# Hybrid step: gated linear recurrence, gated convolution, projections with Strassen products

A Trainium2 kernel in Tile, and a series of changes to it. Each change is traced through the code, then its result is given.

The kernel normalises and transposes the prompt, forms seven operand sets in high and low parts, and runs the projections by `w_in`, all but head 0's first pair, as `strassen` pairs of seven products on the tensor engine. `strassen` is a generator: each pair has 14 trips (7 products, 2 chunks), and evacuations are queued in `later` and run by `flush()` in following trips. `weave` interleaves its trips with the steps of another generator: first `later_sets`, then `hgrn(m)` for each head, which builds the scores `A` level by level and the states, and then `sample_steps` for the eight samples. SBUF tiles share slots by tag with the counts in `BUFS` (1 where a tag is not listed), and PSUM banks come from `ga`, `gb` (2 each) and `h` (4). Accesses to a tile are ordered by tracked dependencies, and a slot passes on when all accesses of its tile are done.

## The kernel

This version passes the check below. Parts that the changes do not touch are left out, as marked.

~~~python
from contextlib import ExitStack
import concourse.bass as bass
import concourse.tile as tile
from concourse import mybir
from concourse.masks import make_identity
from concourse._compat import with_exitstack
F32 = mybir.dt.float32
F32R = mybir.dt.float32r
I32 = mybir.dt.int32
U8 = mybir.dt.uint8
AF = mybir.ActivationFunctionType
ALU = mybir.AluOpType
EPS = 1e-6
HL = 524
HY = 516
NX = 2 * HL
NY = 2 * HY
def cap(t, off, dims):
    a = t[:]
    return bass.AP(a.tensor, a.offset + off, ap=[list(a.ap[0])] + [list(d) for d in dims])
@with_exitstack
def hybrid_step(ctx: ExitStack, tc: tile.TileContext,
# ... lines 23 to 27 left out
    const = ctx.enter_context(tc.tile_pool(name="const", bufs=1))
    sb = ctx.enter_context(tc.tile_pool(name="sb", bufs=1))
    kept = ctx.enter_context(tc.tile_pool(name="kept", bufs=1, space=bass.MemoryType.DRAM))
    psg = ctx.enter_context(tc.tile_pool(name="psg", bufs=2, space=bass.MemoryType.PSUM))
    psh = ctx.enter_context(tc.tile_pool(name="psh", bufs=4, space=bass.MemoryType.PSUM))
    xp = x_prompt[0]
    xs = x_sample.rearrange("b s d -> (b s) d")
    def abank():
        return psg.tile([128, 512], F32, name="ga", tag="ga")
    def bbank():
        return psg.tile([128, 512], F32, name="gb", tag="gb")
    def hbank():
        return psh.tile([128, 512], F32, name="h", tag="h")
    BUFS = {"x": 2, "zs": 2, "w": 3, "wq": 5, "sm": 2, "cs": 2, "sc": 2, "st": 5}
    def slot(tag, n=NX, dt=F32):
        return sb.tile([128, n], dt, name=tag, tag=tag, bufs=BUFS.get(tag, 1))
    ident = const.tile([128, 128], F32, name="ident")
    make_identity(nc, ident)
    ones_r = const.tile([128, 128], F32R, name="ones_r")
# ... lines 47 to 50 left out
    half = const.tile([128, 8], F32, name="half")
    pool.memset(half, -0.5)
    smpv = const.tile([128, 8, 4, 8], F32, name="smpv")
    smpz = const.tile([128, 64], F32, name="smpz")
    cx = const.tile([128, 272], F32, name="cx")
    def rsqrt(out, ms):
        rows, n = ms.shape[0], ms.shape[1]
        pool.tensor_scalar(out=out, in0=ms, scalar1=EPS, scalar2=None, op0=ALU.add)
        pool.tensor_tensor(out=out, in0=out, in1=half[0:rows, 0:n], op=ALU.pow)
    def small(n):
        return slot("st", n)
    def split(src, hi, lo, eng=None):
        act.copy(hi, src)
        (eng or vec).tensor_tensor(out=lo, in0=src, in1=hi.bitcast(F32), op=ALU.subtract)
    def load_quarter(src, kk):
        raw = slot("wq", HL)[:, 0:512]
        sync.dma_start(raw.rearrange("p (k c) -> p k c", k=4),
                       src[512 * kk:512 * kk + 512].rearrange("(k p) c -> p k c", p=128))
        return raw
    def weight(src, hi="w", lo="w", eng=None, places=None):
        raws = [load_quarter(src, kk) for kk in range(2)]
        hi, lo = places or (slot(hi, 1024, F32R), slot(lo, 1024, F32R))
# ... lines 73 to 75 left out
    def sec_of(sec, m):
        c0 = 1024 * sec + 128 * m
        return w_in[0][:, c0:c0 + 128]
    def mm3(pt, wh, wl, xh, xl, first, last, onto=False):
        pe.matmul(pt, wh, xh, start=first, stop=False, skip_group_check=onto)
        pe.matmul(pt, wh, xl, start=False, stop=False, skip_group_check=onto)
        pe.matmul(pt, wl, xh, start=False, stop=last, skip_group_check=onto)
    def factor(j):
        return slot(f"s{j}h", 4 * HL, F32R), slot(f"s{j}l", 4 * HL, F32R)
    def at(b, k):
        return tuple(p[:, HL * k:HL * k + HL] for p in b)
    def whole(h, l, out):
        pool.tensor_tensor(out=out, in0=h.bitcast(F32), in1=l.bitcast(F32), op=ALU.add)
    def drain(g):
        for _ in g:
            pass
    def weave(main, n_main, side, weights):
        total, due, k = float(sum(weights)), 0.0, 0
        for i in range(n_main):
            next(main, None)
            while k < len(weights) and due + 0.5 * weights[k] <= (i + 1) * total / n_main:
                due += weights[k]
                k += 1
                next(side, None)
        drain(side)
    def chunks_of(n):
        return (0, 256), (256, n - 256)
    CH_Y = tuple((h, c0, n) for h in range(2) for c0, n in chunks_of(HY))
# ... lines 104 to 106 left out
    NT = ("u", "a", "s", "ee", "kt", "v", "x", "zs")
    norm = {}
    rows_of = const.tile([128, 4], I32, name="rows_of")
    pool.iota(rows_of, pattern=[[256, 4]], base=255, channel_multiplier=-1)
    wpre, scratch = slot("x", 1024), slot("zs", 1024)
    def load_chunk(c):
        xt = norm[c] = slot(NT[c], 1024)
        if c % 2:
            pool.indirect_dma_start(xt[:, 0:1024], None, xp,
                                    bass.IndirectOffsetOnAxis(ap=rows_of[:, c // 2:c // 2 + 1], axis=0))
        else:
            sync.dma_start(xt[:, 0:1024], xp[128 * c:128 * c + 128, :])
    scale = {}
    def square(c, rows=128):
        ms, rs = small(1), small(1)
        act.activation(out=scratch[0:rows], in_=norm[c][0:rows, 0:1024], func=AF.Square, scale=1.0 / 32.0,
                       accum_out=ms[0:rows])
        rsqrt(rs[0:rows], ms[0:rows])
        scale[c] = rs
    def normalise(c, rows=128):
        xt = norm[c][0:rows, 0:1024]
        vec.scalar_tensor_tensor(out=xt, in0=xt, scalar=scale[c][0:rows, 0:1], in1=wpre[0:rows],
                                 op0=ALU.mult, op1=ALU.mult)
    turned_ = {}
    def turn(c, kk):
        pt = turned_[c, kk] = hbank()
        for k in range(4):
            pe.transpose(pt[:, 128 * k:128 * k + 128], norm[c][:, 512 * kk + 128 * k:512 * kk + 128 * k + 128], ident)
    def turn_high(c, kk, to):
        here = [[HL, 4], [1, 128]]
        act.copy(cap(to[0], 128 * (c // 2), here), cap(turned_[c, kk], 0, [[128, 4], [1, 128]]))
    def turn_low(c, kk, to):
        here = [[HL, 4], [1, 128]]
        vec.tensor_tensor(out=cap(to[1], 128 * (c // 2), here), in0=cap(turned_.pop((c, kk)), 0, [[128, 4], [1, 128]]),
                          in1=cap(to[0], 128 * (c // 2), here).bitcast(F32), op=ALU.subtract)
    def turns(c):
        for kk in range(2):
            turn(c, kk)
    def highs(c):
        for kk in range(2):
            turn_high(c, kk, ((b11, b12), (b21, b22))[kk][c % 2])
    def lows(c):
        for kk in range(2):
            turn_low(c, kk, ((b11, b12), (b21, b22))[kk][c % 2])
    def block(c, kk):
        return norm[c][:, 512 * kk:512 * kk + 512]
    def less(out, a, b, eng):
        eng.tensor_tensor(out=out, in0=a, in1=b, op=ALU.subtract)
    def sums12(i):
        c = 2 * i
        less(block(c + 1, 0), block(c + 1, 0), block(c, 0), vec)
        less(block(c + 1, 1), block(c + 1, 1), block(c + 1, 0), vec)
    def sums34(i):
        c = 2 * i
        less(block(c, 0), block(c + 1, 1), block(c, 0), pool)
        less(block(c, 1), block(c, 1), block(c + 1, 1), pool)
    def load_small():
        xt = norm["s"] = slot("k", 1024)
        sync.dma_start(xt[0:16, 0:1024], meta_tokens)
        sync.dma_start(xt[16:24, 0:1024], xs)
    def turn_small():
        pts = [hbank(), hbank()]
# ... lines 169 to 172 left out
        B = slot("cs", 192)
        for kk, pt in enumerate(pts):
            act.copy(cap(B, 96 * kk, [[12, 4], [48, 2], [1, 4]]), cap(pt, 16, [[24, 4], [4, 2], [1, 4]]))
            act.copy(cap(B, 96 * kk + 4, [[12, 4], [48, 2], [1, 8]]), cap(pt, 15, [[24, 4], [-8, 2], [-1, 8]]))
        return [B[:, 48 * i:48 * i + 48] for i in range(4)]
    def small_parts(src, to):
        here = [[HL, 4], [1, 12]]
        split(src.rearrange("p (k c) -> p k c", k=4), cap(to[0], 512, here), cap(to[1], 512, here))
    def comp(t, base, blocks, b, B):
        return cap(t, base, [[2 * B, blocks], [b, 2], [1, B]])
    tiles = [{} for _ in range(8)]
    vd = [kept.tile([8, 128], F32, name=f"vd{m}", tag=f"vd{m}") for m in range(8)]
    later = []
    def flush():
        todo, later[:] = later[:], []
        for f in todo:
            f()
    def of_head(m, t, h, c0, n):
        if t not in tiles[m]:
            tiles[m][t] = slot(t)
        return tiles[m][t][:, HL * h + c0:HL * h + c0 + n]
    def added(pt, s, out=None):
        if s is None:
            return pt
        out = s if out is None else out
        vec.tensor_tensor(out=out, in0=pt, in1=s, op=ALU.add)
        return out
    def sigmoid(y, n, out=None):
        sg = slot("cs", HL - 256)[:, 0:n] if out is None else out
        act.activation(out=sg, in_=y, func=AF.Sigmoid)
        return sg
    def silu(y, n, use):
        def first():
            sg = sigmoid(y, n)
            later.append(lambda: use(sg))
        later.append(first)
    def i_out(m, h, c0, n, pt, s):
        out = of_head(m, "it", h, c0, n)
        if s is None:
            act.copy(out, pt)
        else:
            added(pt, s, out)
    def f_out(m, h, c0, n, pt, s):
        out = of_head(m, "f", h, c0, n)
        y = added(pt, s, out)
        def gate():
            sigmoid(y, n, out)
            act.activation(out=out, in_=out, func=AF.Identity, scale=omlb[:, m:m + 1], bias=lb[:, m:m + 1])
        later.append(gate)
    def q_out(m, h, c0, n, pt, s):
        out = of_head(m, "x", h, c0, n)
        y = added(pt, s)
        silu(y, n, lambda sg: vec.tensor_tensor(out=out, in0=y, in1=sg, op=ALU.mult))
    def z_out(m, h, c0, n, pt, s):
        out = of_head(m, "zs", h, c0, n)
        y = added(pt, s)
        silu(y, n, lambda sg: vec.scalar_tensor_tensor(out=out, in0=y, scalar=hnorm, in1=sg, op0=ALU.mult, op1=ALU.mult))
    W_HG = [2.6, 1.7, 1.7, 1.8, 1.4, 1.2, 1.9, 1.7, 1.9] + [2.2, 1.3] * 5 + [1.2, 1.2] + [0.6, 0.8, 0.8, 0.8, 1.9, 1.9, 1.2, 1.2, 0.8, 1.2, 1.2]
    def hgrn(m):
        X, F, iT, ZS = (tiles[m][t] for t in ("x", "f", "it", "zs"))
        K = slot("k")
        act.activation(out=K, in_=F, func=AF.Copy, scale=-1.0, bias=1.0)
        V = slot("v", 1024)
        def turned(src, to, g):
            pt = hbank()
            for j in range(4):
                c0 = HL * g + 128 * j
                pe.transpose(pt[:, 128 * j:128 * j + 128], src[:, c0:c0 + 128], ident)
            act.copy(to[:, 512 * g:512 * g + 512], pt)
        for g in range(2):
            turned(iT, V, g)
        ex = slot("ex", 24)
        pool.tensor_copy(cap(ex, 0, [[12, 2], [1, 12]]), cap(iT, 512, [[HL, 2], [1, 12]]))
        yield
        both = [[HL, 2], [1, 512]]
        kms = slot("u", 1024)
        vec.tensor_tensor(out=cap(kms, 0, [[512, 2], [1, 512]]), in0=cap(K, 0, both), in1=cap(X, 0, both), op=ALU.mult)
        yield
        dh, dl = slot("kt", 1024, F32R), slot("s", 1024, F32R)
        act.copy(dh[:, 0:1024], kms[:, 0:1024])
        vec.tensor_tensor(out=cap(X, 0, both), in0=cap(X, 0, both), in1=cap(F, 0, both), op=ALU.mult)
        yield
        vec.tensor_tensor(out=dl[:, 0:1024], in0=kms[:, 0:1024], in1=dh[:, 0:1024].bitcast(F32), op=ALU.subtract)
        pt = hbank()
        pe.transpose(pt[0:24, 0:128], ex, ident)
        vms = slot("vms", 128)
        act.copy(vms[0:24], pt[0:24, 0:128])
        sync.dma_start(vd[m][0:4], vms[0:4])
        sync.dma_start(vd[m][4:8], vms[12:16])
        for i, t in enumerate((F, X, ZS)):
            pool.tensor_copy(cap(smpv, 32 * m + 8 * i, [[4, 2], [1, 4]]), cap(t, 512, [[HL, 2], [1, 4]]))
        yield
        vec.tensor_tensor(out=comp(kms, 0, 256, 1, 1), in0=comp(K, 0, 256, HL + 1, 1), in1=comp(X, 1, 256, HL - 1, 1),
                          op=ALU.mult)
        parts = slot("ee", 1024, F32R)
        ph, pl = parts[:, 0:512], parts[:, 512:1024]
        act.copy(ph, kms[:, 0:512])
        yield
        vec.tensor_tensor(out=pl, in0=kms[:, 0:512], in1=ph.bitcast(F32), op=ALU.subtract)
        A = slot("a", 1024)
        pts = [hbank(), hbank()]
        for g, pt in enumerate(pts):
            pe.matmul(pt, ones_r, dh[:, 512 * g:512 * g + 512], start=True, stop=False)
            pe.matmul(pt, ones_r, dl[:, 512 * g:512 * g + 512], start=False, stop=True)
        yield
        for g, pt in enumerate(pts):
            vec.tensor_tensor(out=cap(A, 512 * g, [[128, 4], [1, 128]]), in0=cap(pt, 0, [[128, 4], [1, 128]]),
                              in1=cap(ident, 0, [[0, 4], [1, 128]]), op=ALU.mult)
        got = hbank()
        pe.matmul(got, ones_r, ph, start=True, stop=False)
        pe.matmul(got, ones_r, pl, start=False, stop=True)
        yield
        def meta_keys():
# ... lines 286 to 301 left out
        def place_scores(l, pt):
            B = 1 << l
            nb = 512 // (2 * B)
            if l < 5:
                vec.copy_predicated(comp(A, B, nb, 512 - B, B),
                                    bass.AP(masks[:].tensor, masks[:].offset + 512 * l,
                                            ap=[list(masks[:].ap[0]), [2 * B, nb], [B, 2], [1, B]]),
                                    comp(pt, 0, nb, B, B))
                return
            for r in range(128 // B):
                ps, cols = slice(B * r, B * r + B), [[128, 4], [1, B]]
                off, base = B * (r - r % 2), (512 if r % 2 else B)
                part = lambda t, o: bass.AP(t.tensor, t.offset + o, ap=[list(t.ap[0])] + cols)
                act.copy(part(A[ps], base + off), part(pt[ps], B * r))
        eb, eo = F, 0
        for l in range(7):
            B = 1 << l
            nb = 512 // (2 * B)
            hb = 512 // B if l else HL
            kc = comp(K, 0, nb, HL + B, B)
            xc = comp(X, B, nb, HL - B, B)
            last = got
            if l:
                got = hbank()
                for j in range(4):
                    pe.matmul(got[:, 128 * j:128 * j + 128], kms[:, ko + 128 * j:ko + 128 * j + 128],
                              comp(X, 128 * j + B, nb // 4, HL - B, B), start=True, stop=True)
            vec.tensor_tensor(out=kc, in0=kc, in1=cap(eb, eo + 1, [[2, nb], [hb - 1, 2], [0, B]]), op=ALU.mult)
            if l:
                place_scores(l - 1, last)
            yield
            if l < 6:
                ko = 512 * ((l + 1) % 2)
                act.copy(comp(kms, ko, nb // 2, 2 * B, 2 * B), comp(K, 0, nb // 2, HL + 2 * B, 2 * B))
            vec.tensor_tensor(out=xc, in0=xc, in1=cap(eb, eo, [[2, nb], [hb + 1, 2], [0, B]]), op=ALU.mult)
            no = 1024 - 1024 // B
            vec.tensor_tensor(out=cap(ee, no, [[nb, 2], [1, nb]]), in0=cap(eb, eo, [[hb, 2], [2, nb]]),
                              in1=cap(eb, eo + 1, [[hb, 2], [2, nb]]), op=ALU.mult)
            eb, eo = ee, no
            if l == 0:
                meta_keys()
# ... lines 343 to 348 left out
            if l == 6:
                pt = hbank()
                pe.matmul(pt[:, 0:128], kmt, vms[0:24], start=True, stop=True)
                act.copy(S0, pt[:, 0:128])
            yield
        KT = slot("kt", 1024)
        place_scores(6, got)
        yield
        turned(K, KT, 0)
        yield
        turned(K, KT, 1)
        yield
        S = slot("s", 1024)
        prev = S0
        states = [prev]
        onb = slot("u", 1024)
        def new_states(g):
            pt = hbank()
            for j in range(4):
                t = 4 * g + j
                i = 4 * (t % 2) + t // 2
                pe.matmul(pt[:, 128 * j:128 * j + 128], KT[:, 128 * i:128 * i + 128], V[:, 128 * i:128 * i + 128],
                          start=True, stop=True)
            return pt
        def chain(g, pt):
# ... lines 374 to 382 left out
        def read_half(g):
            pt = hbank()
            for j in range(4):
                t = 4 * g + j
                c = 512 * (t % 2) + 128 * (t // 2)
                o = pt[:, 128 * j:128 * j + 128]
                pe.matmul(o, A[:, c:c + 128], V[:, c:c + 128], start=True, stop=False)
                cx_ = HL * (t % 2) + 128 * (t // 2)
                pe.matmul(o, X[:, cx_:cx_ + 128], states[t], start=False, stop=True)
            ms = small(4)
            for j in range(4):
                act.activation(out=onb[:, 512 * g + 128 * j:512 * g + 128 * j + 128],
                               in_=pt[:, 128 * j:128 * j + 128], func=AF.Square,
                               scale=128.0 ** -0.5, accum_out=ms[:, j:j + 1])
            rs = small(4)
            rsqrt(rs, ms)
            return pt, rs
        def scaled(g, pt, rs):
            vec.tensor_tensor(out=cap(onb, 512 * g, [[128, 4], [1, 128]]), in0=cap(pt, 0, [[128, 4], [1, 128]]),
                              in1=cap(rs, 0, [[1, 4], [0, 128]]), op=ALU.mult)
        def back(g):
            pt = hbank()
            for j in range(4):
                pe.transpose(pt[:, 128 * j:128 * j + 128], onb[:, 512 * g + 128 * j:512 * g + 128 * j + 128], ident)
            return pt
        def gated(g, pt):
            z = cap(ZS, 256 * g, [[128, 2], [HL, 2], [1, 128]])
            vec.tensor_tensor(out=z, in0=cap(pt, 0, [[256, 2], [128, 2], [1, 128]]), in1=z, op=ALU.mult)
        p0 = new_states(0)
# ... lines 412 to 417 left out
        yield
        sync.dma_start(hgrn_p_out[0, 0, m], S[:, 896:1024])
        scaled(0, *r0)
        r1 = read_half(1)
        yield
        scaled(1, *r1)
        yield
        b0 = back(0)
        yield
        gated(0, b0)
        b1 = back(1)
        yield
        gated(1, b1)
        for h in range(2):
            sync.dma_start(oz_d[m][:, HY * h:HY * h + HY], ZS[:, HL * h:HL * h + HY])
        yield
    def spilled(name):
        return [kept.tile([128, NY], F32, name=f"{name}{m}", tag=f"{name}{m}") for m in range(8)]
    oz_d, ob_d, ga_d, gb_d = (spilled(n) for n in ("oz", "ob", "ga", "gb"))
    def strassen(pairs, tail):
        raws, sums, ops = {}, {}, {}
        def after(j, c, c0, n, o, of_c, held, evac, end):
            cols = slice(c0, c0 + n)
            if j in (0, 2, 4):
                act.copy(held[j][:, cols], o)
            if j == 1:
                evac(0, 0, c0, n, o, held[0][:, cols])
            if j == 4:
                later.append(lambda: evac(1, 1, c0, n, of_c[:, 0:n], held[4][:, cols]))
            if j == 5:
                evac(1, 0, c0, n, o, None)
            if j == 6:
                evac(0, 1, c0, n, o, held[2][:, cols])
                if c:
                    end()
        def load(p, r, kk):
            if p < len(pairs):
                raws[p, r, kk] = load_quarter(pairs[p][0][r], kk)
        def add(p):
            if p < len(pairs):
                a11, a21, a22 = raws[p, 0, 0], raws[p, 1, 0], raws[p, 1, 1]
                s2, s3 = sums[p] = [slot("sm", 512)[:, 0:512] for _ in range(2)]
                pool.tensor_tensor(out=s3, in0=a11, in1=a21, op=ALU.subtract)
                pool.tensor_tensor(out=a21, in0=a21, in1=a22, op=ALU.add)
                pool.tensor_tensor(out=s2, in0=a21, in1=a11, op=ALU.subtract)
        def source(i):
            p, j = divmod(i, 7)
            s2, s3 = sums.get(p, (None, None))
            if j == 6:
                return s2
            return (raws[p, 0, 0], raws[p, 0, 1], s2, raws[p, 1, 0], s3, raws[p, 1, 1])[j] if j != 2 else s2
        def high(i):
            if i < 7 * len(pairs):
                w = ops[i] = slot("w", 1024, F32R)
                act.copy(w[:, 0:512], source(i))
        def low(i):
            p, j = divmod(i, 7)
            if i < 7 * len(pairs):
                w = ops[i]
                (pool if j in pairs[p][2] else vec).tensor_tensor(
                    out=w[:, 512:1024], in0=source(i), in1=w[:, 0:512].bitcast(F32), op=ALU.subtract)
                if j == 2:
                    s2 = sums[p][0]
                    pool.tensor_tensor(out=s2, in0=raws[p, 0, 1], in1=s2, op=ALU.subtract)
        for r, kk in ((0, 0), (0, 1), (1, 0), (1, 1)):
            load(0, r, kk)
        for i in range(2):
            high(i)
            low(i)
        add(0)
        yield
        for p, (_, chunks, _, evac, end) in enumerate(pairs):
            spare = p % 2 and p >= FREE_H
            pa, pb = [hbank() if spare else abank() for _ in range(2)], [bbank(), bbank()]
            held = {}
            for j in range(7):
                i = 7 * p + j
                if j == 0:
                    load(p + 1, 0, 0)
                    load(p + 1, 0, 1)
                if j in (1, 2):
                    load(p + 1, 1, j - 1)
                if j == 3:
                    pc = [bbank(), bbank()]
                w = ops.pop(i)
                dst = (pa, pb, pa, pc, pa, pa, pc)[j] if j > 2 else (pa, pb, pa)[j]
                onto = j in (2, 4, 5, 6)
                if j in (0, 2, 4):
                    held[j] = slot("sc", HL)
                for c, ((c0, n), pt) in enumerate(zip(chunks, dst)):
                    o = pt[:, 0:n]
                    for k in range(4):
                        xh, xl = at(factors[j], k)
                        mm3(o, w[:, 128 * k:128 * k + 128], w[:, 512 + 128 * k:640 + 128 * k],
                            xh[:, c0:c0 + n], xl[:, c0:c0 + n], k == 0 and not onto, k == 3, onto)
                    flush()
                    (low if c else high)(i + 2)
                    if j == 4 and c:
                        add(p + 1)
                    later.append(lambda a=(j, c, c0, n, o, pc[c] if j > 2 else None, held, evac, end): after(*a))
                    if c and p == len(pairs) - 1 and j in tail:
                        tail[j]()
                    yield
        while later:
            flush()
    def head_pairs(m):
        def pair(secs, outs, n):
            return (tuple(sec_of(x, m) for x in secs), chunks_of(n), () if m else (1, 3, 5),
                    lambda r, h, c0, w, pt, s: outs[r](m, h, c0, w, pt, s), lambda: None)
        return [pair((2, 1), (i_out, f_out), HL), pair((0, 3), (q_out, z_out), HY)]
    NEW = 128
    conv = {}
    def u_pair(m):
        got = []
        def u_out(h, c0, n, a):
            C, U = got
            b = C[:, HL * h + c0:HL * h + c0 + n]
            eng = pool if h else vec
            j = c0 // 128
            cols = lambda v, o, dims: bass.AP(v.tensor, v.offset + o, ap=[list(v.ap[0])] + dims)
            eng.tensor_tensor(out=cap(U, (520 if h else 2) + 130 * j, [[130, 2], [1, 128]]),
                              in0=cols(a, 0, [[128, 2], [1, 128]]), in1=cols(b, 0, [[128, 2], [1, 128]]), op=ALU.mult)
            if n > 256:
                eng.tensor_tensor(out=U[:, 1040 + 6 * h:1046 + 6 * h], in0=a[:, 256:262], in1=b[:, 256:262], op=ALU.mult)
        def evac(r, h, c0, n, pt, s):
            if not got:
                got.extend((slot("it"), slot("x", 1052)))
            C = got[0]
            if r == h:
                vec.tensor_tensor(out=C[:, HL * h + c0:HL * h + c0 + n], in0=pt, in1=s, op=ALU.add)
            elif s is None:
                u_out(h, c0, n, pt)
            else:
                vec.tensor_tensor(out=s, in0=pt, in1=s, op=ALU.add)
                u_out(h, c0, n, s)
        def end():
            U = got[1]
            smp = [[6, 2], [1, 4]]
            pool.tensor_copy(U[:, 0:2], cap(U, 1045, [[-1, 2]]))
            pool.tensor_copy(cap(U, 130, [[130, 3], [1, 2]]), cap(U, 521, [[130, 3], [-1, 2]]))
            pool.tensor_copy(cap(U, 648, [[130, 4], [1, 2]]), cap(U, 129, [[130, 4], [-1, 2]]))
            pool.tensor_copy(cap(cx, NEW + 18 * m, [[1, 2]]), cap(U, 911, [[-1, 2]]))
            pool.tensor_copy(cap(cx, NEW + 18 * m + 2, [[2, 8]]), cap(cx, 16 * m + 1, [[2, 8]]))
            pool.tensor_copy(cap(cx, NEW + 18 * m + 3, [[8, 2], [2, 4]]), cap(U, 1040, smp))
            T = conv[m] = slot("zs", NY)
            def taps(h):
                d4 = [[130, 4], [1, 128]]
                o4 = cap(T, HY * h, [[128, 4], [1, 128]])
                sh = (520 + 2, 520 + 1, 520) if h else (0, 1, 2)
                act.activation(out=o4, in_=cap(U, sh[0], d4), func=AF.Copy, scale=tap(0, m))
                for j in (1, 2):
                    vec.scalar_tensor_tensor(out=o4, in0=cap(U, sh[j], d4), scalar=tap(j, m), in1=o4,
                                             op0=ALU.mult, op1=ALU.add)
            def sample_taps():
                ts = cap(T, 512, [[HY, 2], [1, 4]])
                past = lambda r: cap(cx, 16 * m + r, [[8, 2], [2, 4]])
                vec.tensor_scalar(out=ts, in0=past(0), scalar1=tap(0, m), scalar2=None, op0=ALU.mult)
                vec.scalar_tensor_tensor(out=ts, in0=past(1), scalar=tap(1, m), in1=ts, op0=ALU.mult, op1=ALU.add)
                vec.scalar_tensor_tensor(out=ts, in0=cap(U, 1040, smp), scalar=tap(2, m), in1=ts,
                                         op0=ALU.mult, op1=ALU.add)
            later.append(lambda: (taps(0), later.append(lambda: (taps(1), sample_taps()))))
        return (sec_of(5, m), sec_of(6, m)), chunks_of(518), (), evac, end
    def b_pair(m):
        def evac(r, h, c0, n, pt, s):
            t = conv[m][:, HY * h + c0:HY * h + c0 + n]
            y = added(pt, s)
            if r == 0:
                vec.tensor_tensor(out=t, in0=t, in1=y, op=ALU.mult)
            else:
                def rest(sg):
                    vec.tensor_tensor(out=sg, in0=y, in1=sg, op=ALU.mult)
                    vec.tensor_tensor(out=t, in0=t, in1=sg, op=ALU.mult)
                silu(y, n, rest)
        def end():
            later.append(lambda: later.append(lambda: later.append(
                lambda: sync.dma_start(ob_d[m], conv[m][:, 0:NY]))))
        return (sec_of(4, m), sec_of(7, m)), chunks_of(HY), (), evac, end
    def gate_pair(sec, m, dst):
        def evac(r, h, c0, n, pt, s):
            y = added(pt, s)
            def gate():
                out = slot("cs", HL - 256)[:, 0:n] if s is None else s
                sigmoid(y, n, out)
                sync.dma_start(dst[m + r][:, HY * h + c0:HY * h + c0 + n], out)
            later.append(gate)
        return (sec_of(sec, m), sec_of(sec, m + 1)), chunks_of(HY), (), evac, lambda: None
    def context_out():
        for g in range(2):
            pt = hbank()
            for j in range(4):
                c = NEW + 18 * (4 * g + j)
                pe.transpose(pt[0:18, 128 * j:128 * j + 128], cx[:, c:c + 18], ident)
            nct = slot("sm", 512)
            act.copy(nct[0:18], pt[0:18])
            sync.dma_start(conv_p_out[0, 0][:, 512 * g:512 * g + 512], nct[0:2])
            sync.dma_start(conv_s_out[0].rearrange("b j d -> (b j) d")[:, 512 * g:512 * g + 512], nct[2:18])
    def sample_state(m):
        sin, vb = slot(("a", "u")[m % 2], 1024), slot(("ee", "v")[m % 2], 1024)
        sync.dma_start(sin.rearrange("p (b v) -> p b v", b=8), state_hgrn[0, :, m].rearrange("b k v -> k b v"))
        vda = vd[m][:]
        sync.dma_start(vb.rearrange("p (b v) -> p b v", b=8),
                       bass.AP(vda.tensor, vda.offset, ap=[[0, 128], [128, 8], [1, 128]]))
        return sin, vb
    N_SAMPLE = 11
    def sample_steps():
        loaded = sample_state(0)
        for m in range(8):
            f, q, z, kk = (cap(smpv, 32 * m + 8 * i, [[1, 8]]) for i in range(4))
            sin, vb = loaded
            pool.tensor_scalar(out=kk, in0=f, scalar1=-1.0, scalar2=1.0, op0=ALU.mult, op1=ALU.add)
            if m < 7:
                loaded = sample_state(m + 1)
            yield
            s3 = [[128, 8], [1, 128]]
            over = lambda i: cap(smpv, 32 * m + 8 * i, [[1, 8], [0, 128]])
            vec.tensor_tensor(out=cap(sin, 0, s3), in0=cap(sin, 0, s3), in1=over(0), op=ALU.mult)
            pool.tensor_copy(cap(qz, 0, [[33, 8]]), q)
            yield
            vec.tensor_tensor(out=cap(vb, 0, s3), in0=cap(vb, 0, s3), in1=over(3), op=ALU.mult)
            yield
            vec.tensor_tensor(out=sin, in0=sin, in1=vb, op=ALU.add)
            sync.dma_start(hgrn_s_out[0, :, m].rearrange("b k v -> k b v"), sin.rearrange("p (b v) -> p b v", b=8))
            yield
            yield
            pt = hbank()
            for b in (0, 2, 4, 6, 1, 3, 5, 7):
                q0 = 32 * (b // 2)
                pe.matmul(pt[q0:q0 + 32, 0:128], qz[:, 32 * b:32 * b + 32], sin[:, 128 * b:128 * b + 128],
                          start=(b % 2 == 0), stop=(b % 2 == 1))
            yield
            act.copy(vb[:, 0:128], pt[:, 0:128])
            yield
            pt = hbank()
            pe.transpose(pt[:, 0:128], vb[:, 0:128], ident)
            yield
            ov, o3 = cap(pt, 0, [[34, 4], [1, 2]]), [[2, 4], [1, 2]]
            so = slot("so", 24)
            act.activation(out=cap(so, 0, o3), in_=ov, func=AF.Square)
            vec.tensor_tensor(out=cap(so, 8, o3), in0=ov, in1=cap(smpv, 32 * m + 16, o3), op=ALU.mult)
            yield
            pt = hbank()
            pe.matmul(pt[:, 0:8], ones, so[:, 0:8], start=True, stop=True)
            yield
            act.activation(out=so[:, 16:24], in_=pt[:, 0:8], func=AF.Copy, scale=1.0 / 128.0)
            rsqrt(so[:, 16:24], so[:, 16:24])
            pool.tensor_tensor(out=smpz[:, 8 * m:8 * m + 8], in0=so[:, 8:16], in1=so[:, 16:24], op=ALU.mult)
            yield
    def place(tag, n, dt=F32R):
        t = slot(tag, n * NX, dt)
        return [t[:, NX * i:NX * i + NY] for i in range(n)]
    def one(*tags, dt=F32R):
        return [place(t, 1, dt)[0] for t in tags]
    RAWS = ("it", "u", "v", "a", "ee")
    def fill(src, parts, ks, places):
        raws = {}
        for k in ks:
            raws[k] = slot(RAWS[k % 5], NY)
            sync.dma_start(raws[k], src[k])
            if src is oz_d:
                pool.tensor_copy(cap(raws[k], 512, [[HY, 2], [1, 4]]), cap(smpz, 8 * k, [[4, 2], [1, 4]]))
        his, los = places
        for k, hi, lo in zip(ks, his, los):
            split(raws[k][:, 0:NY], hi, lo)
            parts[k] = hi, lo
    def in_factor(j):
        return place(f"s{j}h", 2), place(f"s{j}l", 2)
    pa, pb = {}, {}
    tail = {j: lambda ks=ks, f=f: fill(oz_d, pa, ks, in_factor(f))
            for j, ks, f in ((0, (0, 1), 0), (1, (2, 3), 1), (2, (4, 5), 2), (3, (6, 7), 3))}
    gates = [gate_pair(8, m, ga_d) for m in (0, 2, 4, 6)] + [gate_pair(9, m, gb_d) for m in (0, 2, 4, 6)]
    stream_of = [head_pairs(0)[1]]
    for m in range(1, 8):
        vf, qz_ = head_pairs(m)
        stream_of += [gates[m - 1], vf, qz_]
    stream_of += [f(m) for m in range(8) for f in (u_pair, b_pair)] + [gates[7]]
    FREE_H = 25
    stream = strassen(stream_of, tail)
    C0, C1 = chunks_of(HL)
    factors = [b11, b21, t2, b12, t3, t4, b22]
    load_chunk(0)
    load_chunk(1)
    load_chunk(3)
    sync.dma_start(wpre, norm_pre.broadcast_to([128, 1024]))
    load_chunk(2)
    ri = [load_quarter(sec_of(2, 0), kk) for kk in range(2)]
    pv = slot("sm", 512)
    sync.dma_start(pv[0:16, 0:128], lb_logits.rearrange("j (m c) -> (j m) c", c=128))
    sync.dma_start(pv[16:40, 0:128], conv_w[0].rearrange("j (m c) -> (j m) c", c=128))
    sync.dma_start(pv[40:41, 0:128], hgrn_norm)
    rf = [load_quarter(sec_of(1, 0), kk) for kk in range(2)]
    load_chunk(4)
# ... lines 709 to 711 left out
    def w_high(r, w, kk):
        act.copy(w[0][:, 512 * kk:512 * kk + 512], r[kk])
    def w_low(r, w, kk):
        ks = slice(512 * kk, 512 * kk + 512)
        pool.tensor_tensor(out=w[1][:, ks], in0=r[kk], in1=w[0][:, ks].bitcast(F32), op=ALU.subtract)
    def plain(w, h, c0, n):
        pt = (abank if w is wi else bbank)()[:, 0:n]
        for k in range(8):
            xh, xl = at(((b11, b12), (b21, b22))[k // 4][h], k % 4)
            ks = slice(128 * k, 128 * k + 128)
            mm3(pt, w[0][:, ks], w[1][:, ks], xh[:, c0:c0 + n], xl[:, c0:c0 + n], k == 0, k == 7)
        return lambda: (i_out if w is wi else f_out)(0, h, c0, n, pt, None)
    square(0)
    load_chunk(5)
    load_chunk(7)
    square(2)
    normalise(0)
    turns(0)
    normalise(2)
    highs(0)
    square(1)
    lows(0)
    turns(2)
    for kk in range(2):
        w_high(ri, wi, kk)
        w_low(ri, wi, kk)
    highs(2)
    normalise(1)
    lows(2)
    square(3)
    for kk in range(2):
        w_high(rf, wf, kk)
        w_low(rf, wf, kk)
    e1 = plain(wi, 0, *C0)
    turns(1)
    normalise(3)
    highs(1)
    lows(1)
    square(4)
    turns(3)
    normalise(4)
    square(6)
    highs(3)
    lows(3)
# ... lines 756 to 763 left out
    vecs = const.tile([128, 41], F32, name="vecs")
    act.copy(vecs, pvp[:, 0:41])
    hnorm = vecs[:, 40:41]
    def tap(j, m):
        return vecs[:, 16 + 8 * j + m:17 + 8 * j + m]
    lbt = const.tile([128, 4, 8], F32, name="lbt")
# ... lines 770 to 833 left out
    masks = const.tile([128, 5, 4, 128], U8, name="masks")
    def later_sets():
        todo = [(c + 1, 0, b12) for c in (0, 2, 4, 6)] + [(c, 0, t3) for c in (0, 2, 4, 6)]
        todo += [(c, 1, t4) for c in (0, 2, 4, 6)]
        for n in range(0, 14, 2):
            for c, kk, to in todo[n:n + 2]:
                turn(c, kk)
            if n == 2:
                small_parts(s12, b12)
            if n == 4:
                small_parts(s11, t3)
                small_parts(s21, t4)
            for c, kk, to in todo[n - 2:n] if n else ():
                turn_high(c, kk, to)
                turn_low(c, kk, to)
            yield
        cst = slot("v", 1024)
        sync.dma_start(cst[0:16, 0:1024], state_conv[0].rearrange("b j d -> (b j) d"))
        pf = slot("k", 256, I32)
        pool.iota(pf[:, 0:128], pattern=[[0, 128]], base=0, channel_multiplier=1)
        pool.iota(pf[:, 128:256], pattern=[[1, 128]], base=0, channel_multiplier=0)
        for l in range(5):
            if l:
                vec.tensor_scalar(out=pf[:, 0:256], in0=pf[:, 0:256], scalar1=1, scalar2=None,
                                  op0=ALU.logical_shift_right)
            vec.tensor_tensor(out=masks[:, l], in0=cap(pf, 0, [[0, 4], [1, 128]]), in1=cap(pf, 128, [[0, 4], [1, 128]]),
                              op=ALU.is_equal)
        yield
        cp = hbank()
        for m in range(8):
            pe.transpose(cp[:, 16 * m:16 * m + 16], cst[0:16, 128 * m:128 * m + 128],
                         ident[0:16, 0:16])
        act.copy(cx[:, 0:128], cp[:, 0:128])
        yield
    weave(stream, 14, later_sets(), [1] * 9)
    for m in range(8):
        weave(stream, 42, hgrn(m), W_HG)
    qz = slot("kt", 256)
    pool.memset(qz, 0.0)
    weave(stream, 14 * 13 - 6, sample_steps(), [1] * (8 * N_SAMPLE))
    drain(stream)
    context_out()
    ordered.close()
    merged = place("s4h", 2, F32) + place("s4l", 2, F32) + place("s5h", 2, F32) + place("s5l", 2, F32)
    def y_gemm(w, parts, evac):
        wh, wl = w
        banks = [b() for b in ((hbank,) * 4 if y_gemm.n % 2 else (abank, abank, bbank, bbank))]
        y_gemm.n += 1
        for k in range(8):
            ks = slice(128 * k, 128 * k + 128)
            xh, xl = parts[k]
            for (h, c0, n), pt in zip(CH_Y, banks):
                o = HY * h + c0
                mm3(pt[:, 0:n], wh[:, ks], wl[:, ks], xh[:, o:o + n], xl[:, o:o + n], k == 0, k == 7)
        for (h, c0, n), pt in zip(CH_Y, banks):
            evac(slice(HY * h + c0, HY * h + c0 + n), pt[:, 0:n])
    y_gemm.n = 0
    def gate_in(src, m):
        g = slot("x")
        sync.dma_start(g[:, 0:NY], src[m])
        return g
    def w_y(w, m):
        return weight(w[0][:, 128 * m:128 * m + 128], lo=("f", "s")[m % 2])
# ... lines 897 to 912 left out
    smp = slot("vms", 128, F32R)
    def out_weight(k, hi, lo):
        wo[k] = hi[:, 0:1024], lo[:, 0:1024]
        for h in range(2):
# ... lines 917 to 919 left out
    def merged_parts(m, hi, lo):
        gp[m] = hi, lo
        M = merged[m]
# ... lines 923 to 932 left out
        def ev(ys, pt):
            vec.tensor_tensor(out=g[:, ys], in0=pt, in1=g[:, ys], op=ALU.mult)
            vec.tensor_tensor(out=merged[m][:, ys], in0=merged[m][:, ys], in1=g[:, ys], op=ALU.add)
# ... lines 936 to 954 left out
    sync.dma_start(wpost[:, 0:1024], norm_post.broadcast_to([128, 1024]))
    def residual(rows, y, ms, xt, dst):
        rs = small(1)
        vec.tensor_scalar(out=rs[0:rows], in0=ms[0:rows, 0:1], scalar1=ms[0:rows, 1:2], scalar2=EPS,
                          op0=ALU.add, op1=ALU.add)
        pool.tensor_tensor(out=rs[0:rows], in0=rs[0:rows], in1=half[0:rows, 0:1], op=ALU.pow)
        for h in range(2):
# ... lines 962 to 964 left out
            sync.dma_start(dst[:, hs], y[0:rows, hs])
    def half_out(rows, src, y, ms, h):
        hs = slice(512 * h, 512 * h + 512)
        sq = slot("sm", 512)
        act.activation(out=sq[0:rows], in_=src, func=AF.Square, scale=1.0 / 32.0, accum_out=ms[0:rows, h:h + 1])
        vec.tensor_tensor(out=y[0:rows, hs], in0=src, in1=wpost[0:rows, hs], op=ALU.mult)
    def token_in(t):
        xt = [slot("wq", 512)[:, 0:512] for h in range(2)]
        for h in range(2):
            sync.dma_start(xt[h], xp[128 * t:128 * t + 128, 512 * h:512 * h + 512])
        return xt
    def out_step(t, h, k, pt):
        ts, hs = slice(128 * t, 128 * t + 128), slice(512 * h, 512 * h + 512)
        gh, gl = gp[k]
        wh, wl = wo[k]
        mm3(pt, gh[:, ts], gl[:, ts], wh[:, hs], wl[:, hs], k == 0, k == 7)
# ... lines 981 to 1012 left out
_INS = ['x_prompt', 'x_sample', 'state_hgrn', 'state_conv', 'meta_tokens', 'w_in', 'norm_pre', 'norm_post',
        'lb_logits', 'hgrn_norm', 'conv_w', 'w_a', 'w_b', 'w_o']
_OUTS = [((1, 1024, 1024), 'float32'), ((8, 1, 1024), 'float32'), ((1, 1, 8, 128, 128), 'float32'),
         ((1, 8, 8, 128, 128), 'float32'), ((1, 1, 2, 1024), 'float32'), ((1, 8, 2, 1024), 'float32')]
def kernel(**inputs):
# ... lines 1018 to 1022 left out
    for name in _INS:
        a = _np.ascontiguousarray(inputs[name])
        arrays[f"in_{name}_dram"] = a
        args.append(nc.dram_tensor(f"in_{name}_dram", a.shape, mybir.dt.from_np(a.dtype), kind="ExternalInput").ap())
    for i, (shape, dtype) in enumerate(_OUTS):
        dt = mybir.dt.from_np(_np.dtype(dtype))
        args.append(nc.dram_tensor(f"out_{i}_dram", shape, dt, kind="ExternalOutput").ap())
# ... lines 1030 to 1034 left out
~~~

## The check

Each version is built for the chip and then run in the instruction-level simulator with its race detector on. The run must end, and the outputs must be finite and agree with the reference within bounds. A version can fail by a data race (a PSUM bank conflict among them), a semaphore race, a deadlock, NaN or inf, wrong values, a read of memory that it has not written, or a refusal by the build. The simulator fills memory that was never written with NaN and refuses most reads of bytes that still belong to an earlier tile. Tile gives a tile its slot at its first write; tiles of one tag take their slots in the order in which the code first writes them, while other ready work may be reordered; a deadlock over slots is found when the kernel is built.

## Change 1, to the kernel above

~~~diff
--- before.py
+++ after.py
@@ -183,6 +183,12 @@
     tiles = [{} for _ in range(8)]
     vd = [kept.tile([8, 128], F32, name=f"vd{m}", tag=f"vd{m}") for m in range(8)]
     later = []
+    staged = [True]
+    def then(f):
+        if staged[0]:
+            later.append(f)
+        else:
+            f()
     def flush():
         todo, later[:] = later[:], []
         for f in todo:
@@ -205,7 +211,7 @@
         def first():
             sg = sigmoid(y, n)
             later.append(lambda: use(sg))
-        later.append(first)
+        then(first)
     def i_out(m, h, c0, n, pt, s):
         out = of_head(m, "it", h, c0, n)
         if s is None:
@@ -218,7 +224,7 @@
         def gate():
             sigmoid(y, n, out)
             act.activation(out=out, in_=out, func=AF.Identity, scale=omlb[:, m:m + 1], bias=lb[:, m:m + 1])
-        later.append(gate)
+        then(gate)
     def q_out(m, h, c0, n, pt, s):
         out = of_head(m, "x", h, c0, n)
         y = added(pt, s)
@@ -327,12 +333,11 @@
                     pe.matmul(got[:, 128 * j:128 * j + 128], kms[:, ko + 128 * j:ko + 128 * j + 128],
                               comp(X, 128 * j + B, nb // 4, HL - B, B), start=True, stop=True)
             vec.tensor_tensor(out=kc, in0=kc, in1=cap(eb, eo + 1, [[2, nb], [hb - 1, 2], [0, B]]), op=ALU.mult)
-            if l:
-                place_scores(l - 1, last)
-            yield
             if l < 6:
                 ko = 512 * ((l + 1) % 2)
                 act.copy(comp(kms, ko, nb // 2, 2 * B, 2 * B), comp(K, 0, nb // 2, HL + 2 * B, 2 * B))
+            if l:
+                place_scores(l - 1, last)
             vec.tensor_tensor(out=xc, in0=xc, in1=cap(eb, eo, [[2, nb], [hb + 1, 2], [0, B]]), op=ALU.mult)
             no = 1024 - 1024 // B
             vec.tensor_tensor(out=cap(ee, no, [[nb, 2], [1, nb]]), in0=cap(eb, eo, [[hb, 2], [2, nb]]),
@@ -353,7 +358,6 @@
             yield
         KT = slot("kt", 1024)
         place_scores(6, got)
-        yield
         turned(K, KT, 0)
         yield
         turned(K, KT, 1)
@@ -421,7 +425,6 @@
         r1 = read_half(1)
         yield
         scaled(1, *r1)
-        yield
         b0 = back(0)
         yield
         gated(0, b0)
@@ -443,7 +446,7 @@
             if j == 1:
                 evac(0, 0, c0, n, o, held[0][:, cols])
             if j == 4:
-                later.append(lambda: evac(1, 1, c0, n, of_c[:, 0:n], held[4][:, cols]))
+                then(lambda: evac(1, 1, c0, n, of_c[:, 0:n], held[4][:, cols]))
             if j == 5:
                 evac(1, 0, c0, n, o, None)
             if j == 6:
@@ -490,6 +493,8 @@
             spare = p % 2 and p >= FREE_H
             pa, pb = [hbank() if spare else abank() for _ in range(2)], [bbank(), bbank()]
             held = {}
+            if p == len(pairs) - 1:
+                tail["load"]()
             for j in range(7):
                 i = 7 * p + j
                 if j == 0:
@@ -514,7 +519,7 @@
                     (low if c else high)(i + 2)
                     if j == 4 and c:
                         add(p + 1)
-                    later.append(lambda a=(j, c, c0, n, o, pc[c] if j > 2 else None, held, evac, end): after(*a))
+                    then(lambda a=(j, c, c0, n, o, pc[c] if j > 2 else None, held, evac, end): after(*a))
                     if c and p == len(pairs) - 1 and j in tail:
                         tail[j]()
                     yield
@@ -599,7 +604,7 @@
                 out = slot("cs", HL - 256)[:, 0:n] if s is None else s
                 sigmoid(y, n, out)
                 sync.dma_start(dst[m + r][:, HY * h + c0:HY * h + c0 + n], out)
-            later.append(gate)
+            then(gate)
         return (sec_of(sec, m), sec_of(sec, m + 1)), chunks_of(HY), (), evac, lambda: None
     def context_out():
         for g in range(2):
@@ -667,28 +672,41 @@
         return [t[:, NX * i:NX * i + NY] for i in range(n)]
     def one(*tags, dt=F32R):
         return [place(t, 1, dt)[0] for t in tags]
-    RAWS = ("it", "u", "v", "a", "ee")
-    def fill(src, parts, ks, places):
+    RAWS = ("it", "u", "v", "a", "ee", "f", "k", "kt")
+    def load_in(src, ks, tags):
         raws = {}
         for k in ks:
-            raws[k] = slot(RAWS[k % 5], NY)
+            raws[k] = slot(tags[k % len(tags)], NY)
             sync.dma_start(raws[k], src[k])
             if src is oz_d:
                 pool.tensor_copy(cap(raws[k], 512, [[HY, 2], [1, 4]]), cap(smpz, 8 * k, [[4, 2], [1, 4]]))
-        his, los = places
-        for k, hi, lo in zip(ks, his, los):
-            split(raws[k][:, 0:NY], hi, lo)
-            parts[k] = hi, lo
+        return raws
+    def parts_of(raw, k, parts, hi, lo):
+        split(raw[:, 0:NY], hi, lo)
+        parts[k] = hi, lo
+    def fill(src, parts, ks, places):
+        raws = load_in(src, ks, RAWS[:5])
+        for k, hi, lo in zip(ks, *places):
+            parts_of(raws[k], k, parts, hi, lo)
     def in_factor(j):
         return place(f"s{j}h", 2), place(f"s{j}l", 2)
     pa, pb = {}, {}
-    tail = {j: lambda ks=ks, f=f: fill(oz_d, pa, ks, in_factor(f))
-            for j, ks, f in ((0, (0, 1), 0), (1, (2, 3), 1), (2, (4, 5), 2), (3, (6, 7), 3))}
+    turn_in, homes = {}, {}
+    def at_tail(ks):
+        def go():
+            for k in ks:
+                if k not in homes:
+                    his, los = in_factor(k // 2)
+                    homes.update({k + i: (his[i], los[i]) for i in range(2)})
+                parts_of(turn_in[k], k, pa, *homes[k])
+        return go
+    tail = {j: at_tail(ks) for j, ks in enumerate(((0,), (1, 2), (3, 4), (5,), (6,), (7,)))}
+    tail["load"] = lambda: turn_in.update(load_in(oz_d, range(8), RAWS))
     gates = [gate_pair(8, m, ga_d) for m in (0, 2, 4, 6)] + [gate_pair(9, m, gb_d) for m in (0, 2, 4, 6)]
     stream_of = [head_pairs(0)[1]]
     for m in range(1, 8):
         vf, qz_ = head_pairs(m)
-        stream_of += [gates[m - 1], vf, qz_]
+        stream_of += [vf, gates[m - 1], qz_]
     stream_of += [f(m) for m in range(8) for f in (u_pair, b_pair)] + [gates[7]]
     FREE_H = 25
     stream = strassen(stream_of, tail)
@@ -866,8 +884,14 @@
         act.copy(cx[:, 0:128], cp[:, 0:128])
         yield
     weave(stream, 14, later_sets(), [1] * 9)
+    while later:
+        flush()
+    ordered.close()
+    staged[0] = False
     for m in range(8):
         weave(stream, 42, hgrn(m), W_HG)
+    staged[0] = True
+    ordered.enter_context(tc.manual_schedule())
     qz = slot("kt", 256)
     pool.memset(qz, 0.0)
     weave(stream, 14 * 13 - 6, sample_steps(), [1] * (8 * N_SAMPLE))
~~~

The change runs the `hgrn` weaves outside the manual schedule with `then` calling steps directly, moves `place_scores`, reorders `gates`, and loads all eight tail inputs when the last pair starts. Two things are to be checked: whether slots shared by `hgrn` and the stream can always be released in first-write order, and whether `smpz` is final and the `RAWS` slots are releasable when `tail["load"]` runs.

The printed `hgrn` and pairs 1 to 21 share only the tags `it` and `f` (1 slot) and `x` and `zs` (2). Beside `hgrn(m)` the next head's first pair writes `it` in trip 3; `hgrn`'s first step, with all reads of `iT`, is coded after trip 2, as 1.3 ≤ 2·48.2/42. `f` is first written in trip 9, but level 0 reads `F` after trip 12, so that write waits. The steps up to level 0 need only head m's tiles and `hgrn`'s own tags, nothing behind the waiting write, and outside the manual schedule they go ahead. `x` and `zs` have a slot each for heads m and m+1; `hgrn(m - 1)` is drained by then. Beside `hgrn(7)`, `u_pair(1)` first writes `U` in trip 39, and the steps that read `X` need nothing behind that write.

`tail["load"]()` runs before trip 533 of 546, and the weaves take 526, so it falls in `drain(stream)`. `sample_steps` is drained: `smpz` is complete, and `u`, `v`, `a`, `ee` and `qz` in `kt` have had their last access. `f` and `k` ended with `hgrn(7)`, and `it` with `u_pair(7)`, two pairs back. All eight slots release.

Verdict: it passes the check.

Result: the version passed the check.

## Change 2, on top of change 1

~~~diff
--- before.py
+++ after.py
@@ -207,11 +207,11 @@
         sg = slot("cs", HL - 256)[:, 0:n] if out is None else out
         act.activation(out=sg, in_=y, func=AF.Sigmoid)
         return sg
-    def silu(y, n, use):
+    def silu(y, n, use, now=False):
         def first():
             sg = sigmoid(y, n)
             later.append(lambda: use(sg))
-        then(first)
+        first() if now else then(first)
     def i_out(m, h, c0, n, pt, s):
         out = of_head(m, "it", h, c0, n)
         if s is None:
@@ -228,16 +228,18 @@
     def q_out(m, h, c0, n, pt, s):
         out = of_head(m, "x", h, c0, n)
         y = added(pt, s)
-        silu(y, n, lambda sg: vec.tensor_tensor(out=out, in0=y, in1=sg, op=ALU.mult))
+        silu(y, n, lambda sg: vec.tensor_tensor(out=out, in0=y, in1=sg, op=ALU.mult), s is None)
     def z_out(m, h, c0, n, pt, s):
         out = of_head(m, "zs", h, c0, n)
         y = added(pt, s)
-        silu(y, n, lambda sg: vec.scalar_tensor_tensor(out=out, in0=y, scalar=hnorm, in1=sg, op0=ALU.mult, op1=ALU.mult))
-    W_HG = [2.6, 1.7, 1.7, 1.8, 1.4, 1.2, 1.9, 1.7, 1.9] + [2.2, 1.3] * 5 + [1.2, 1.2] + [0.6, 0.8, 0.8, 0.8, 1.9, 1.9, 1.2, 1.2, 0.8, 1.2, 1.2]
+        silu(y, n, lambda sg: vec.scalar_tensor_tensor(out=out, in0=y, scalar=hnorm, in1=sg, op0=ALU.mult, op1=ALU.mult), s is None)
+    W_HG = [0.8, 1.7, 1.7, 1.8, 1.4, 1.2, 1.9, 3.3] + [3.2] * 5 + [2.2] + [0.8, 0.8, 0.8, 1.9, 1.9, 1.2, 1.2, 1.2, 1.2]
     def hgrn(m):
         X, F, iT, ZS = (tiles[m][t] for t in ("x", "f", "it", "zs"))
         K = slot("k")
         act.activation(out=K, in_=F, func=AF.Copy, scale=-1.0, bias=1.0)
+        for i, t in enumerate((F, X, ZS)):
+            pool.tensor_copy(cap(smpv, 32 * m + 8 * i, [[4, 2], [1, 4]]), cap(t, 512, [[HL, 2], [1, 4]]))
         V = slot("v", 1024)
         def turned(src, to, g):
             pt = hbank()
@@ -265,8 +267,6 @@
         act.copy(vms[0:24], pt[0:24, 0:128])
         sync.dma_start(vd[m][0:4], vms[0:4])
         sync.dma_start(vd[m][4:8], vms[12:16])
-        for i, t in enumerate((F, X, ZS)):
-            pool.tensor_copy(cap(smpv, 32 * m + 8 * i, [[4, 2], [1, 4]]), cap(t, 512, [[HL, 2], [1, 4]]))
         yield
         vec.tensor_tensor(out=comp(kms, 0, 256, 1, 1), in0=comp(K, 0, 256, HL + 1, 1), in1=comp(X, 1, 256, HL - 1, 1),
                           op=ALU.mult)
@@ -592,7 +592,7 @@
                 def rest(sg):
                     vec.tensor_tensor(out=sg, in0=y, in1=sg, op=ALU.mult)
                     vec.tensor_tensor(out=t, in0=t, in1=sg, op=ALU.mult)
-                silu(y, n, rest)
+                silu(y, n, rest, s is None)
         def end():
             later.append(lambda: later.append(lambda: later.append(
                 lambda: sync.dma_start(ob_d[m], conv[m][:, 0:NY]))))
~~~

The change lets `silu` issue its sigmoid at once when `s` is None, moves the copies into `smpv` to the start of `hgrn`, and replaces the weights `W_HG`. Two things are to be checked: whether the sample columns of `F`, `X` and `ZS` are final in code order when `smpv` is copied, and whether each `sg` keeps its `cs` slot until its `use` has read it.

The new `W_HG` sums to 43.0, so `hgrn`'s first step, with the `smpv` copies, is coded after trip 1 (0.4 ≤ 43.0/42). For head 0 the loop `while later: flush()` has already run every deferred product. For a later head the last sample columns of `X` come from product 6, chunk 1, in the last trip of its `qz_` pair. `staged[0]` is False there, so its sigmoid is issued in that trip and its product sits in `later`. The `flush()` inside trip 1 issues it, ahead of the copies. `ZS` ends one product earlier, and `F` two pairs earlier. All three are final.

`cs` has 2 slots. `s is None` arises for product 5. Unstaged, each `use` is flushed in the next trip before that trip's sigmoid, so one tile is live. Staged, the flush in trip j = 5, c = 1 fills two: (1,1) chunk 0 and (1,0) chunk 0. The next flush runs, in order, a `use`, a sigmoid, a `use`, a sigmoid. Each new first write follows the read that ends an older tile, so no `sg` is displaced early.

Verdict: it passes the check.

Result: the version passed the check.

## Change 3, to the kernel above

~~~diff
--- before.py
+++ after.py
@@ -247,10 +247,13 @@
         both = [[HL, 2], [1, 512]]
         kms = slot("u", 1024)
         vec.tensor_tensor(out=cap(kms, 0, [[512, 2], [1, 512]]), in0=cap(K, 0, both), in1=cap(X, 0, both), op=ALU.mult)
+        turned(iT, V, 1)
         yield
         dh, dl = slot("kt", 1024, F32R), slot("s", 1024, F32R)
         act.copy(dh[:, 0:1024], kms[:, 0:1024])
         vec.tensor_tensor(out=cap(X, 0, both), in0=cap(X, 0, both), in1=cap(F, 0, both), op=ALU.mult)
+        ex = slot("ex", 24)
+        pool.tensor_copy(cap(ex, 0, [[12, 2], [1, 12]]), cap(iT, 512, [[HL, 2], [1, 12]]))
         yield
         vec.tensor_tensor(out=dl[:, 0:1024], in0=kms[:, 0:1024], in1=dh[:, 0:1024].bitcast(F32), op=ALU.subtract)
         pt = hbank()
@@ -327,9 +330,6 @@
                     pe.matmul(got[:, 128 * j:128 * j + 128], kms[:, ko + 128 * j:ko + 128 * j + 128],
                               comp(X, 128 * j + B, nb // 4, HL - B, B), start=True, stop=True)
             vec.tensor_tensor(out=kc, in0=kc, in1=cap(eb, eo + 1, [[2, nb], [hb - 1, 2], [0, B]]), op=ALU.mult)
-            if l:
-                place_scores(l - 1, last)
-            yield
             if l < 6:
                 ko = 512 * ((l + 1) % 2)
                 act.copy(comp(kms, ko, nb // 2, 2 * B, 2 * B), comp(K, 0, nb // 2, HL + 2 * B, 2 * B))
~~~

The change adds a later `turned(iT, V, 1)` and a later copy into a new `ex` tile beside the existing ones, and removes `place_scores(l - 1, last)` and a `yield` from the level loop. Two things are to be checked: whether `V` and the `ex` tile that is transposed hold this head's values, and whether `A` holds every level's scores when `read_half` reads it.

The added `turned(iT, V, 1)` is coded after trip 4 of the head's 42, and the second `ex` copy after trip 5. For heads 0 to 6 the gate pair fills trips 1 to 14, so the next head's `i_out` has not yet taken the `it` slot; beside head 7 `u_pair(0)` first writes `it` in trip 4, and that write waits for these two reads. Columns 512 to 1023 of `V` receive the same values twice. The name `ex` moves to a second tile, whose copy precedes `pe.transpose(pt[0:24, 0:128], ex, ident)`; the first one is written and left. `V` and `ex` hold this head's values.

`A` starts as bank times `ident`, which leaves the diagonal and zeros elsewhere. Each level's scores sit in `got`; `last = got` saved them for `place_scores(l - 1, last)`, which is gone. For l = 1 to 6 `got` is rebound to a new bank, so levels 0 to 5 are computed and never read. After the diagonal, only `place_scores(6, got)` writes `A`. Level l holds 64·2^l causal pairs per 128 tokens, so 4032 of 8128 stay zero. `read_half` multiplies this `A` by `V`, and the prompt output is wrong, while the states, built from `KT` and `V`, are not.

Verdict: it gives wrong values.

Result: the version gave wrong values.

~~~text
output 0 (1, 1024, 1024): relative error 7.940e-01 (under 2e-2 is asked for); farthest at (0, 595, 486): 43.960914611816406 for -6.609279632568359
output 1 (8, 1, 1024): relative error 1.068e-06 (under 2e-2 is asked for); farthest at (5, 0, 302): -5.291982650756836 for -5.291932106018066
output 2 (1, 1, 8, 128, 128): relative error 1.316e-06 (under 2e-2 is asked for); farthest at (0, 0, 1, 125, 115): -1.0070617198944092 for -1.0070686340332031
output 3 (1, 8, 8, 128, 128): relative error 8.806e-07 (under 2e-2 is asked for); farthest at (0, 6, 7, 119, 68): 1.5501320362091064 for 1.550121784210205
output 4 (1, 1, 2, 1024): relative error 8.123e-07 (under 2e-2 is asked for); farthest at (0, 0, 0, 736): -2.2595767974853516 for -2.2595715522766113
[cut]
~~~

## Change 4, on top of change 1

~~~diff
--- before.py
+++ after.py
@@ -233,11 +233,13 @@
         out = of_head(m, "zs", h, c0, n)
         y = added(pt, s)
         silu(y, n, lambda sg: vec.scalar_tensor_tensor(out=out, in0=y, scalar=hnorm, in1=sg, op0=ALU.mult, op1=ALU.mult))
-    W_HG = [2.6, 1.7, 1.7, 1.8, 1.4, 1.2, 1.9, 1.7, 1.9] + [2.2, 1.3] * 5 + [1.2, 1.2] + [0.6, 0.8, 0.8, 0.8, 1.9, 1.9, 1.2, 1.2, 0.8, 1.2, 1.2]
+    W_HG = [0.8, 1.7, 1.7, 1.8, 1.4, 1.2, 1.9, 3.3] + [3.2] * 5 + [2.2] + [0.8, 0.8, 0.8, 1.9, 1.9, 1.2, 1.2, 1.2, 1.2]
     def hgrn(m):
         X, F, iT, ZS = (tiles[m][t] for t in ("x", "f", "it", "zs"))
         K = slot("k")
         act.activation(out=K, in_=F, func=AF.Copy, scale=-1.0, bias=1.0)
+        for i, t in enumerate((F, X, ZS)):
+            pool.tensor_copy(cap(smpv, 32 * m + 8 * i, [[4, 2], [1, 4]]), cap(t, 512, [[HL, 2], [1, 4]]))
         V = slot("v", 1024)
         def turned(src, to, g):
             pt = hbank()
@@ -265,8 +267,6 @@
         act.copy(vms[0:24], pt[0:24, 0:128])
         sync.dma_start(vd[m][0:4], vms[0:4])
         sync.dma_start(vd[m][4:8], vms[12:16])
-        for i, t in enumerate((F, X, ZS)):
-            pool.tensor_copy(cap(smpv, 32 * m + 8 * i, [[4, 2], [1, 4]]), cap(t, 512, [[HL, 2], [1, 4]]))
         yield
         vec.tensor_tensor(out=comp(kms, 0, 256, 1, 1), in0=comp(K, 0, 256, HL + 1, 1), in1=comp(X, 1, 256, HL - 1, 1),
                           op=ALU.mult)
@@ -884,8 +884,6 @@
         act.copy(cx[:, 0:128], cp[:, 0:128])
         yield
     weave(stream, 14, later_sets(), [1] * 9)
-    while later:
-        flush()
     ordered.close()
     staged[0] = False
     for m in range(8):
~~~

The change moves the copies into `smpv` to the start of `hgrn`, replaces the weights `W_HG`, and removes the loop that empties `later` before `ordered.close()`. Two things are to be checked: whether entries left in `later` run correctly once `staged[0]` is False, and whether the sample columns of `X` and `ZS` are written, for head 0 too, before `smpv` is copied from them.

After `weave(stream, 14, later_sets(), [1] * 9)` pair 0 leaves three entries in `later`: the last `z_out` product, the sigmoid of product 6's chunk 0, and `after` for product 6's chunk 1. They run in the first `flush()` of the next weave. The first writes the rest of `ZS`. The second writes an `sg` and queues its `use`. The third adds into `held[2]`, and `then(first)` calls the sigmoid at once, but `later.append(lambda: use(sg))` still queues the product. Their order is right; two products of `q_out` wait for the flush of trip 2.

The new `W_HG` sums to 43.0, so `hgrn(0)`'s first step follows trip 1: 0.5·0.8 ≤ 43.0/42. It copies columns 512 to 515 and 1036 to 1039 of `F`, `X` and `ZS` into `smpv`. In `X` the first group was written in product 1's evacuation. The second belongs to half 1, chunk (256, 260), columns 780 to 1039, whose writer is the `use` still queued for trip 2. The copy reads part of head 0's `x` tile before anything has written it.

Verdict: it reads memory that it has not written, or goes out of bounds.

Result: the version read memory that it had not written, or went out of bounds.

~~~text
RuntimeError: Attempt to read data for sbuf tensor x_771 (id: 82) accessed memory that's partially uninitialized
~~~

## Change 5, on top of change 1

~~~diff
--- before.py
+++ after.py
@@ -228,12 +228,14 @@
     def q_out(m, h, c0, n, pt, s):
         out = of_head(m, "x", h, c0, n)
         y = added(pt, s)
-        silu(y, n, lambda sg: vec.tensor_tensor(out=out, in0=y, in1=sg, op=ALU.mult))
+        sg = sigmoid(y, n)
+        later.append(lambda: (vec if s is None else pool).tensor_tensor(out=out, in0=y, in1=sg, op=ALU.mult))
     def z_out(m, h, c0, n, pt, s):
         out = of_head(m, "zs", h, c0, n)
         y = added(pt, s)
-        silu(y, n, lambda sg: vec.scalar_tensor_tensor(out=out, in0=y, scalar=hnorm, in1=sg, op0=ALU.mult, op1=ALU.mult))
-    W_HG = [2.6, 1.7, 1.7, 1.8, 1.4, 1.2, 1.9, 1.7, 1.9] + [2.2, 1.3] * 5 + [1.2, 1.2] + [0.6, 0.8, 0.8, 0.8, 1.9, 1.9, 1.2, 1.2, 0.8, 1.2, 1.2]
+        sg = sigmoid(y, n)
+        later.append(lambda: vec.scalar_tensor_tensor(out=out, in0=y, scalar=hnorm, in1=sg, op0=ALU.mult, op1=ALU.mult))
+    W_HG = [0.8, 1.7, 1.7, 1.8, 1.4, 1.2, 1.9, 3.3] + [3.2] * 5 + [2.2] + [0.8, 0.8, 0.8, 1.9, 1.9, 1.2, 1.2, 1.2, 1.2]
     def hgrn(m):
         X, F, iT, ZS = (tiles[m][t] for t in ("x", "f", "it", "zs"))
         K = slot("k")
@@ -265,8 +267,6 @@
         act.copy(vms[0:24], pt[0:24, 0:128])
         sync.dma_start(vd[m][0:4], vms[0:4])
         sync.dma_start(vd[m][4:8], vms[12:16])
-        for i, t in enumerate((F, X, ZS)):
-            pool.tensor_copy(cap(smpv, 32 * m + 8 * i, [[4, 2], [1, 4]]), cap(t, 512, [[HL, 2], [1, 4]]))
         yield
         vec.tensor_tensor(out=comp(kms, 0, 256, 1, 1), in0=comp(K, 0, 256, HL + 1, 1), in1=comp(X, 1, 256, HL - 1, 1),
                           op=ALU.mult)
~~~

The change issues the sigmoids of `q_out` and `z_out` at once, gives `q_out`'s products to `pool`, replaces `W_HG`, and removes the copies of `F`, `X` and `ZS` into `smpv` from `hgrn`. Two things are to be checked: whether every operand of the `pool` product lies in SBUF, and whether `smpv` holds each head's sample values when `sample_steps` reads it.

`q_out` is row 0 of its pair, so `strassen` calls it as `evac(0, 0, ...)` with `held[0]` and `evac(0, 1, ...)` with `held[2]`; `s` is an SBUF tile both times. `added` then writes the sum into `s` and returns it, so `y` lies in `sc`, `sg` in `cs` and `out` in `x`, all SBUF. The Trainium skill's PSUM page bars GpSimd from PSUM, and the `s is None` case, where `y` would be the bank, goes to `vec`. The `pool` product is legal.

`smpv` keeps four groups of eight columns per head: `f`, `q`, `z` and `kk` at 32m, 32m + 8, 32m + 16 and 32m + 24. The removed loop over `(F, X, ZS)` filled the first three from each head's sample columns. `sample_steps` itself fills only the fourth, and does so from the first: `pool.tensor_scalar(out=kk, in0=f, scalar1=-1.0, ...)` opens head 0. Its `in0` is columns 0 to 7, to which the head's `F` is now never copied. That first instruction reads memory of `smpv` that was never written.

Verdict: it reads memory that it has not written, or goes out of bounds.

Result: the version read memory that it had not written, or went out of bounds.

~~~text
RuntimeError: Attempt to read data for sbuf tensor smpv_80 (id: 10) accessed memory that's uninitialized
~~~

## Change 6, to the kernel above

~~~diff
--- before.py
+++ after.py
@@ -689,7 +689,7 @@
     for m in range(1, 8):
         vf, qz_ = head_pairs(m)
         stream_of += [gates[m - 1], vf, qz_]
-    stream_of += [f(m) for m in range(8) for f in (u_pair, b_pair)] + [gates[7]]
+    stream_of += [gates[7]] + [f(m) for m in range(8) for f in (u_pair, b_pair)]
     FREE_H = 25
     stream = strassen(stream_of, tail)
     C0, C1 = chunks_of(HL)
@@ -723,15 +723,15 @@
         return lambda: (i_out if w is wi else f_out)(0, h, c0, n, pt, None)
     square(0)
     load_chunk(5)
+    square(2)
     load_chunk(7)
-    square(2)
     normalise(0)
     turns(0)
+    square(1)
     normalise(2)
     highs(0)
-    square(1)
+    turns(2)
     lows(0)
-    turns(2)
     for kk in range(2):
         w_high(ri, wi, kk)
         w_low(ri, wi, kk)
~~~

The change moves `gates[7]` ahead of the `u_pair` and `b_pair` sequence, so `b_pair(7)` ends the stream, and reorders squares, loads and turns in the prologue. Two things are to be checked: whether the "h" banks and "st" slots suffice with `turns(2)` before `lows(0)` and `square(1)` before `normalise(2)`, and whether the shifted `spare` pairs and `tail` fills leave slots still in use untouched.

Each `turns(c)` takes two `h` banks, which `lows(c)` reads last. With `turns(2)` ahead of `lows(0)`, chunks 0 and 2 hold 2 + 2 = 4 of 4 banks; `turns(1)`, the next to ask, comes after `lows(2)`. Each `square` takes two of five `st` slots. The first-write order is that of squares 0, 2, 1, so the sixth tile, `rs` of chunk 1, needs one release. By then `rsqrt` has read the first `ms`, and `normalise(0)` the first `rs`.

Spare pairs, odd p from 25, are now `u_pair(1)` to `u_pair(7)`. Each holds two `h` banks, and `sample_steps` holds one at a time, 3 of 4. The last pair, p = 38, starts at trip 533, past the 526 woven ones, so `sample_steps` has left `u`, `v`, `a` and `ee`. `it` holds `C` of `u_pair(7)`, p = 37, last read by `after` for product 6, chunk 1, in the flush of trip 1 of p = 38. `tail[0]()` runs at the end of trip 2, so its load follows that read, and `raws[5]` follows the `split` of `raws[0]`.

Verdict: it passes the check.

Result: the version passed the check.

## Change 7, on top of change 2

~~~diff
--- before.py
+++ after.py
@@ -247,18 +247,18 @@
                 c0 = HL * g + 128 * j
                 pe.transpose(pt[:, 128 * j:128 * j + 128], src[:, c0:c0 + 128], ident)
             act.copy(to[:, 512 * g:512 * g + 512], pt)
-        for g in range(2):
-            turned(iT, V, g)
-        ex = slot("ex", 24)
-        pool.tensor_copy(cap(ex, 0, [[12, 2], [1, 12]]), cap(iT, 512, [[HL, 2], [1, 12]]))
+        turned(iT, V, 0)
         yield
         both = [[HL, 2], [1, 512]]
         kms = slot("u", 1024)
         vec.tensor_tensor(out=cap(kms, 0, [[512, 2], [1, 512]]), in0=cap(K, 0, both), in1=cap(X, 0, both), op=ALU.mult)
+        turned(iT, V, 1)
         yield
         dh, dl = slot("kt", 1024, F32R), slot("s", 1024, F32R)
         act.copy(dh[:, 0:1024], kms[:, 0:1024])
         vec.tensor_tensor(out=cap(X, 0, both), in0=cap(X, 0, both), in1=cap(F, 0, both), op=ALU.mult)
+        ex = slot("ex", 24)
+        pool.tensor_copy(cap(ex, 0, [[12, 2], [1, 12]]), cap(iT, 512, [[HL, 2], [1, 12]]))
         yield
         vec.tensor_tensor(out=dl[:, 0:1024], in0=kms[:, 0:1024], in1=dh[:, 0:1024].bitcast(F32), op=ALU.subtract)
         pt = hbank()
~~~

The change moves the second-half transpose of `iT` into `V` to the second step of `hgrn`, and the copy from `iT` into `ex` to the third. Two things are to be checked: whether these later reads of `iT` can complete before the next head's `i_out` takes the `it` slot, and whether `ex` and both halves of `V` are written before their readers run.

`W_HG` sums to 43.0, 1.024 a trip, so the second step of `hgrn` is coded after trip 2 (1.65 ≤ 2.05) and the third after trip 4 (3.35 ≤ 4.10). The pair beside them first writes the single `it` slot in trip 3, at `evac(0, 0, ...)`. The second transpose of `iT` stands before that write, the `ex` copy after it, so the write waits for the copy. The copy needs only `iT`, complete since the last weave, and the `ex` slot, last read by the drained `hgrn(m - 1)`. Nothing it needs depends on the new `it` tile. This part runs after `ordered.close()`, so the `pool` copy may be issued while the `vec` add waits; no circle forms.

`ex` is written in the third step, and its reader `pe.transpose(pt[0:24, 0:128], ex, ident)` is in the fourth. `V` gets columns 0 to 511 in the first step and 512 to 1023 in the second. Its printed readers, the matmuls of `new_states` and `read_half`, follow the seven levels. Both tiles are complete before they are read.

Verdict: it passes the check.

Result: the version passed the check.
